# A change to a kernel

A Trainium2 kernel in raw Bass. Each change is traced through the code before it is run; then its result is given, and at the end why.

## The inputs

From the reference program:

~~~python
D_MODEL = 1024
BATCH = 1
SEQ = 1024
DEPTH = 2
GRID_W = 64
CTX_LEN = 256
N_EVEN = (DEPTH + 1) // 2
N_ODD = DEPTH // 2
EPS = 1e-6
ROPE_BASE = 10000.0
BLOCK = 128
F_GROUPS = 4
F_GROUP_DIM = 128
F_WIDTH = F_GROUPS * F_GROUP_DIM
MLA_HEADS = 8
MLA_NOPE = 64
MLA_ROPE = 32
MLA_V = 64
MLA_Q_RANK = 384
MLA_KV_RANK = 256
MLA_WIDTH = MLA_HEADS * MLA_V
MLA_SCALE = 1.0 / math.sqrt(MLA_NOPE + MLA_ROPE)
EVEN_SPLITS = (F_WIDTH, F_WIDTH, MLA_Q_RANK, MLA_KV_RANK, MLA_ROPE, MLA_WIDTH)
EVEN_IN = sum(EVEN_SPLITS)
KV_COL0 = 2 * F_WIDTH + MLA_Q_RANK
KV_COL1 = KV_COL0 + MLA_KV_RANK + MLA_ROPE
EVEN_OUT = F_WIDTH + MLA_WIDTH
GQA_HEADS = 16
GQA_KV_HEADS = 4
GQA_GROUP = GQA_HEADS // GQA_KV_HEADS
GQA_HEAD_DIM = 64
WINDOW = 128
GQA_Q = GQA_HEADS * GQA_HEAD_DIM
GQA_KV = GQA_KV_HEADS * GQA_HEAD_DIM
GQA_WIDTH = GQA_Q
GQA_SCALE = 1.0 / math.sqrt(GQA_HEAD_DIM)
ODD_SPLITS = (GQA_Q, GQA_KV, GQA_KV, GQA_WIDTH)
ODD_IN = sum(ODD_SPLITS)
N_EVEN_2 = (DEPTH + 1) // 2
def setup_inputs(seed=0):
    out = dict(first_inputs(seed))
    for name, value in second_inputs(seed + 1).items():
        if name != "x":
            out[name + "_2"] = value
    return out
def setup_inputs(seed=0):
    import zlib
    import numpy as np
    out = dict(_drawn_inputs(seed))
    spreads = {}
    factors = {'norm_g': 7.305,
     'e_q_norm': 8.0,
     'e_kv_norm': 8.0,
     'o_sink': 8.0,
     'lru_b_a_2': 64.0,
     'lru_b_x_2': 49.539}
    for name, (base, spread) in spreads.items():
        noise = np.random.default_rng([zlib.crc32(name.encode()), seed]).standard_normal(out[name].shape)
        drawn = base * np.exp(spread * noise) if base else spread * noise
        out[name] = __import__('jax').numpy.asarray(drawn.astype(out[name].dtype))
    for name, factor in factors.items():
        out[name] = (out[name] * factor).astype(out[name].dtype)
    return out
~~~

## The kernel

This version passes the check below. Parts that the changes do not touch are left out, as marked.

~~~python
from contextlib import ExitStack
import math
import numpy as np
import concourse.bass as bass
from concourse import mybir
F32 = mybir.dt.float32
F32R = mybir.dt.float32r
BF16 = mybir.dt.bfloat16
U32 = mybir.dt.uint32
ALU = mybir.AluOpType
ACT = mybir.ActivationFunctionType
AX_X = mybir.AxisListType.X
P = 128
D = 1024
KT = D // P
S = 1024
CTX = 256
NL, NCT = S // P, CTX // P
NT = NL + NCT
COLS = S + CTX
EPS = 1e-6
NEG = -1e30
F_G = 4
# ... lines 24 to 42 left out
WSLOT = KT * 512
VA = {"b_mod": 0, "norm_g": 48, "c": 64, "c_ctx": 72, "q_norm": 80, "kv_norm": 83}
NVA = 85
VB = {"pre": 128, "lb": 144, "conv_w": 148, "conv_b": 164, "b_a": 168, "b_x": 172, "lam": 176}
NVB = 52
CB_ID, CB_CAUSAL, CB_QD, CB_KD, CB_GC = 0, 128, 256, 260, 264
# ... lines 49 to 103 left out
        self.own, self.ins, self.sem = own, ins, None
    def then_inc(self, sem, n):
        self.ins.then_inc(sem, n)
        self.own.count[sem.name] = self.own.count.get(sem.name, 0) + n
        self.sem, self.at = sem, self.own.count[sem.name]
        return self
class InOrder:
    def __init__(self, eng, step):
        self.eng, self.step, self.last, self.count = eng, step, None, {}
# ... lines 113 to 121 left out
def build(nc, A, out):
    with ExitStack() as ctx:
        def sb(name, shape, dt=F32):
            return ctx.enter_context(nc.sbuf_tensor(name, shape, dt))
        def sem(name):
            return ctx.enter_context(nc.semaphore(name))
# ... lines 128 to 133 left out
        HT = sb("HT", [P, KT * COLS])
        MIXT = sb("MIXT", [P, KT, COLS])
        W = sb("W", [P, WS, WSLOT])
        WORK = sb("WORK", [P, 18176])
# ... lines 138 to 144 stand in the diff
        SMX = sb("SMX", [P, 48])
        ONES = sb("ONES", [P, P])
        BF = sb("BF", [P, 4 * P], BF16)
        SINK = sb("SINK", [P, GH])
        EPSC = sb("EPSC", [P, 1])
        IDENT = BASE[:, CB_ID:CB_ID + P]
        NEG_MAX, SINK_E, RECIP = SMX[:, 0:16], SM[:, 24:40], SM[:, 40:56]
        SUMS = [SMX[:, 16:32], SMX[:, 32:48]]
        NEG_SINK = SM[:, 8:24]
        ID_BF, WIN_BF, STRICT_BF = BF[:, 0:P], BF[:, P:3 * P], BF[:, 3 * P:4 * P]
        HTv = HT[:, :].rearrange("p (k c) -> p k c", k=KT)
        def work(off, n):
            return WORK[:, off:off + n]
        XIN = [work(0, 1024), work(1024, 1024)]
        YB = [work(2048, 1024), work(3072, 1024)]
        XN = [work(4096, 1024), work(5120, 1024)]
        GB_OF = {b: [work(6144, 1024), work(7168, 1024)] for b in (1, 3, 4)}
        GB_OF[2] = [work(8704, 1024), work(6144, 1024)]
        DIAG_OF = {1: work(8192, 512), 2: work(7680, 512)}
# ... lines 164 to 170 stand in the diff
        X2 = nc.dram_tensor("x2_scratch", [S, D], F32)
        X3 = nc.dram_tensor("x3_scratch", [S, D], F32)
        const_in = sem("const_in")
        rows_in = sem("rows_in")
        tab_in = sem("tab_in")
# ... lines 176 to 181 stand in the diff
        unit_ready = sem("unit_ready")
        ev = {"act": sem("act_evicted"), "dve": sem("dve_evicted")}
        act_step = sem("act_step")
        dve_step = sem("dve_step")
        pool_step = sem("pool_step")
        to_act = sem("to_act")
        to_dve = sem("to_dve")
# ... lines 189 to 198 left out
        layer_done = sem("layer_done")
        zeroed = sem("zeroed")
        diag_ready = sem("diag_ready")
        silu_ready = sem("silu_ready")
        gw_in = sem("gw_in")
        rt_zero = sem("rt_zero")
        stream_out = sem("stream_out")
# ... lines 206 to 218 left out
        units, by_index, n_by = {}, [], {"act": 0, "dve": 0}
# ... lines 220 to 229 left out
        def open_unit(pe, key, by):
            assert key not in units, key
            bank = ring["next"]
            ring["next"] = (bank + 1) % ring["size"]
            n_by[by] += 1
            bank_is_free(pe, bank)
            units[key] = (len(by_index), by, n_by[by], PS[:, bank * 512:(bank + 1) * 512])
            by_index.append(key)
            last_in_bank[bank] = (by, n_by[by])
            return units[key][3]
        def view(eng, key):
            u, _, _, place = units[key]
            eng.wait_ge(unit_ready, u + 1)
            return place
        def take(eng, key, by):
            assert units[key][1] == by, (key, by)
            return view(eng, key)
        def pe_read(eng, key):
            eng.wait_ge(unit_ready, units[key][0] + 1)
        def landed(eng, *keys):
            for key in keys:
                _, b, n, _ = units[key]
                eng.wait_ge(ev[b], n)
        def rows_by_tile(w, c0, c1):
            return w.rearrange("(k p) n -> p k n", p=P)[:, :, c0:c1]
        mod_w = [A["w_mod"][l] for l in range(2)]
        e_in, e_out = A["e_w_in"][0], A["e_w_out"][0]
        o_in, o_out = A["o_w_in"][0], A["o_w_out"][0]
        r_in, r_out = A["even_w_in_2"][0], A["even_w_out_2"][0]
        h_in, h_out = A["odd_w_in_2"][0], A["odd_w_out_2"][0]
# ... lines 260 to 270 stand in the diff
        add("q_a", rows_by_tile(e_in, 1024, 1408))
        add("kv_a", rows_by_tile(e_in, 1408, 1696))
# ... lines 273 to 277 left out
        for name, c0, n in [("g_kv", 1024, 2), ("g_gate", 1536, 4), ("g_q", 0, 4)]:
# ... lines 279 to 283 left out
        for name, c0 in (("r_gate", 1024), ("s_gate", 3072)):
            for m in range(2):
                add(f"{name}{m}", rows_by_tile(r_in, c0 + 256 * m, c0 + 256 * m + 256))
        for name, c0 in (("r_qk", 0), ("r_v", 512), ("s_q", 1536), ("s_k", 2048), ("s_v", 2560)):
# ... lines 288 to 291 left out
        for name, c0 in (("l_x", 2048), ("l_gate", 2560), ("h_gate", 1536), ("h_f", 512), ("h_i", 1024), ("h_q", 0)):
# ... lines 293 to 298 left out
        chunk_at = {name: n for n, (name, _) in enumerate(chunks)}
        def slot_view(n):
            _, src = chunks[n]
            k, w = src.shape[1], src.shape[2]
            return W[:, n % WS, 0:k * w].rearrange("p (k n) -> p k n", k=k)
        def weights(eng, name):
            n = chunk_at[name]
            loads = sum(src is not None for _, src in chunks[n % WS:n + 1:WS])
            eng.wait_ge(w_in[n % WS], 16 * loads)
            return slot_view(n)
# ... lines 309 to 368 left out
        def h_cuts(b, i):
# ... lines 370 to 374 left out
            if t >= 4:
                high = WORK_R[:, second_high[b]:second_high[b] + 4096].rearrange("p (k c) -> p k c", k=KT)
                return [(slice(0, KT), high[:, :, (t - 4) * P:(t - 3) * P])]
            cc = slice((t % 2) * P, (t % 2 + 1) * P)
# ... lines 379 to 384 stand in the diff
        h_before, cuts = {}, 0
        for b, i in bounds:
            if b in h_early:
                h_before[b, i] = cuts
# ... lines 389 to 394 stand in the diff
            def __init__(self, name, jobs, base, wide, bufs, lag):
                self.name, self.jobs, self.base, self.wide, self.bufs, self.lag = name, jobs, base, wide, bufs, lag
# ... lines 397 to 416 left out
        mla.P = [work(3840, 1280), work(5120, 1280)]
        mla.RX = work(16896, 512)
        mla.PT = [work(6400, 1280), work(15616, 1280)]
        gqa.P = [HTv[:, 2 * n:2 * n + 2, 512:1152] for n in range(2)]
# ... lines 421 to 447 left out
        UT = work(0, 5120).rearrange("p (g c) -> p g c", g=F_G)
# ... lines 449 to 461 left out
        SUMT = [work(8192, GH), work(8208, GH)]
# ... lines 463 to 490 left out
        def cols_of(n):
            _, g, kb = blocks[n]
# ... lines 493 to 517 left out
        def heads4(ap, n=4):
            return ap.rearrange("p (h c) -> p h c", h=n)
        block = ctx.enter_context(nc.Block())
        @block.tensor
        def _(pe):
            mm = nc.tensor.matmul
            used = [0]
            def done_with(ins, name):
# ... lines 526 to 531 stand in the diff
                bank = open_unit(pe, key, by)
                src = HTv if src is None else src
# ... lines 534 to 572 left out
            def transposes(key, ins_, by, m=P):
                bank = open_unit(pe, key, by)
# ... lines 575 to 607 stand in the diff
                bank = open_unit(pe, ("gb", l, j, n), "dve")
                finish_unit(mm(bank, ONES[:, :], DIAG_OF[l + 1], start=True, stop=True))
            gate_row.n = 0
            def x_transposes(b, i):
                n = bound_at[b, i]
                pe.wait_ge(xn_done, n + 1)
                x = XN[n % 2]
                for half in range(2):
                    transposes(("xt", b, i, half), [x[:, (4 * half + q) * P:(4 * half + q + 1) * P] for q in range(4)],
                               "act" if half == 0 else "dve")
            def boundary(b, name, first=None, behind=None):
                tiles = [i for bb, i in bounds if bb == b]
                if b == 1:
                    for j in range(2):
                        for n in range(2):
                            gate_row(0, j, n)
                for n, i in enumerate(tiles):
                    pe.wait_ge(mix_low, split_at[b, i] + 1)
                    for half in range(2):
                        bank = open_unit(pe, ("y", b, i, half), "dve" if b < 3 else "act")
                        c = slice(i * P, (i + 1) * P)
                        for k in range(KT):
                            if n == 0:
                                slab_split(f"{name}{half}", k)
                            high, low = HTR[:, k, c], MIXT_R[:, k, c]
                            wh, wl = high_of(f"{name}{half}")[:, k, :], low_of(f"{name}{half}")[:, k, :]
                            mm(bank, high, wh, start=k == 0, stop=False)
                            mm(bank, low, wh, start=False, stop=False)
                            last = mm(bank, high, wl, start=False, stop=k == KT - 1)
                        if i == tiles[-1]:
                            done_with(last, f"{name}{half}")
                            pe.wait_ge(w_used, used[0])
                            pe.sem_inc(unit_ready, 1)
                        else:
                            finish_unit(last)
                    if n == 0 and behind:
                        behind()
                    if n >= 2 and b < 4:
                        x_transposes(b, tiles[n - 2])
                if b < 4:
# ... lines 648 to 660 stand in the diff
                for j in range(att.steps):
                    if j < J:
# ... lines 663 to 692 left out
                    if att in recip_at and 0 <= jj < J and att.jobs[jj][1] == att.heads - 1:
                        t, _ = att.jobs[jj]
                        pe.wait_ge(recip_ready, recip_at[att] + t + 1)
                        for k in range(att.heads // 8):
# ... lines 697 to 721 stand in the diff
            w = weights(pe, "fft")[:, 0, :]
            MS = w[:, 0:2048].rearrange("p (a r c) -> p a r c", a=NL, r=2)
# ... lines 724 to 750 left out
            pe.wait_ge(unit_ready, len(by_index))
# ... lines 752 to 766 left out
            pe.wait_ge(unit_ready, len(by_index))
# ... lines 768 to 888 left out
            def gqa_transposes(p):
                t, _ = pairs[p]
# ... lines 891 to 1142 left out
            pe.sem_inc(layer_done, 1)
            boundary(4, "h_out")
        @block.scalar
        def _(act):
# ... lines 1147 to 1149 left out
            def link(ins):
                ins.then_inc(act_step, 1)
            def from_dve():
                got[0] += 1
                act.wait_ge(to_act, got[0])
            def give(ins):
                ins.then_inc(to_dve, 1)
# ... lines 1157 to 1162 left out
            rows = [
# ... lines 1164 to 1169 left out
                (1, VB["b_x"] - 128, flat(A["lru_b_x_2"], 4)), (1, VB["lam"] - 128, flat(A["lru_lambda_2"], 4)),
            ]
# ... lines 1172 to 1189 stand in the diff
                        ins = f(HTv[:, q, c], bank[:, q * P:(q + 1) * P], ACT.Identity,
                                scale=ASC[:, b, q, j:j + 1], bias=MOD[:, b, q, j:j + 1])
                    else:
                        p = VB["pre"] + 8 * (b - 2) + q
                        ins = f(HTv[:, q, c], bank[:, q * P:(q + 1) * P], ACT.Copy, scale=VC[:, p:p + 1])
                ins.then_inc(ev["act"], 1)
            def y_rows(b, i):
                n = bound_at[b, i]
                for half in range(2):
                    bank = take(act, ("y", b, i, half), "act")
                    f(JUNK_OF[b][:, 0:512], bank, ACT.Square, accum_out=SM[:, 4 + half:5 + half])
                    f(YB[n % 2][:, half * 512:(half + 1) * 512], bank, ACT.Copy).then_inc(ev["act"], 1)
                from_dve()
                give(f(SM[:, 7:8], SM[:, 6:7], ACT.Sqrt, scale=1.0 / D, bias=EPSC[:, :]))
            def split_high(name, slab=None):
                high, was = split[name]
                if was is not None:
                    act.wait_ge(w_used, chunk_at[was] + 1)
                w = weights(act, name)
                m = slab_step[name]
                for k in range(0, KT, m):
                    if slab is None or slab == k:
                        f(high[:, k:k + m, :], w[:, k:k + m, :], ACT.Copy).then_inc(w_high, 1)
            def h_split_high(b, i):
                landed(act, ("xt", b, i, 0), ("xt", b, i, 1))
                for ks, high in h_cuts(b, i):
                    f(high, HTv[:, ks, i * P:(i + 1) * P], ACT.Copy).then_inc(h_high, 1)
            def high_parts(i):
                c = slice(i * P, (i + 1) * P)
                f(HTR[:, :, c], MIXT[:, :, c], ACT.Copy).then_inc(mix_high, 1)
            def boundary(b, first=None):
                tiles = [i for bb, i in bounds if bb == b]
                if b:
                    act.wait_ge(layer_done, closes[b])
                if b in (1, 3, 4):
                    high_parts(tiles[0])
                    for half in range(2):
                        split_high(f"{out_chunks[b]}{half}")
                    high_parts(tiles[1])
                for n, i in enumerate(tiles):
                    if b and n + 2 < len(tiles):
                        if b == 2:
                            landed(act, ("rt", "gqa", tiles[n + 2] - NCT, 0), ("rt", "gqa", tiles[n + 2] - NCT, 1))
                        high_parts(tiles[n + 2])
                    if b >= 3:
                        y_rows(b, i)
                    if b == 2:
                        norm_stat(bound_at[b, i])
                    if b < 4:
                        norm_stat(bound_at[b, i])
                    if n >= 2 and b < 4:
                        x_evict(b, tiles[n - 2])
                    if n >= 3 and b in h_early and tiles[n - 3] in h_early[b]:
                        h_split_high(b, tiles[n - 3])
                    if n == 6 and b in first_half:
                        split_high(first_half[b])
                if b < 4:
                    x_evict(b, tiles[-2])
                    late = [i for i in tiles if b and i not in h_early[b]]
                    if b in (1, 2):
                        for i in late[:-1]:
                            h_split_high(b, i)
                    if first:
                        first()
                    x_evict(b, tiles[-1])
                    if b == 3:
                        pe_read(act, ("xt", b, tiles[-1], 1))
                        for i in late[:-1]:
                            h_split_high(b, i)
                    if b:
                        h_split_high(b, tiles[-1])
            def silu_gate(name, kt0, groups):
                for c0, c1 in groups:
                    for q in range(4):
                        bank = take(act, (name, q, c0), "act")
                        f(MIXT[:, kt0 + q, c0:c1], bank[:, 0:c1 - c0], ACT.Silu).then_inc(ev["act"], 1)
            def copy_unit(key, dst, n, rows=P):
                bank = take(act, key, "act")
                f(dst, bank[0:rows, 0:n] if len(dst.shape) == 2 else bank[0:rows, 0:n].rearrange("p (h c) -> p h c", h=dst.shape[1]),
                  ACT.Copy).then_inc(ev["act"], 1)
# ... lines 1270 to 1286 left out
            def softmax(att, scale):
                def run(j):
                    from_dve()
                    t, h = att.jobs[j]
                    n = n_keys(att, t)
                    f(att.P[j % 2][:, 0:n], score_at(att, j)[:, 0:n], ACT.Exp, bias=NEG_MAX[:, h:h + 1], scale=scale,
# ... lines 1293 to 1298 stand in the diff
                    copy_unit(("f_in", q, c0), UT[:, q, c0:c1], c1 - c0)
            silu_gate("m_gate", 4, TG)
            for n, (tag, ka) in enumerate([("l", k) for k in range(NL)] + [("c", k) for k in range(NCT)]):
# ... lines 1302 to 1304 left out
                for gp in range(2):
                    bank = take(act, ("fp", tag, ka, gp), "act")
                    f(FP[n % 2][:, 2 * gp:2 * gp + 2, :, :].rearrange("p g r c -> p (g r c)"), bank, ACT.Copy).then_inc(ev["act"], 1)
            for n in range(NT + 1):
# ... lines 1309 to 1313 left out
                if n:
# ... lines 1315 to 1319 left out
                    f(KPT[64:96, c], bank[64:96, 256:384], ACT.Copy).then_inc(ev["act"], 1)
# ... lines 1321 to 1332 left out
            act.wait_ge(stream_out, 2)
# ... lines 1334 to 1341 left out
            for n in range(4):
                for g, (c0, c1) in enumerate(TGL):
                    for r in range(2):
                        bank = take(act, ("g_gate", 2 * n + r, c0), "act")
                        f(MIXT[:, 2 * n + r, c0:c1], bank, ACT.Silu).then_inc(ev["act"], 1)
# ... lines 1347 to 1353 left out
            def gqa_weigh(p):
# ... lines 1355 to 1359 left out
                for i in range(2):
                    h = 2 * a + i
                    if has_tail(p):
                        f(gqa.P[p % 2][:, i, 512:640], tail[:, i, :], ACT.Exp, bias=NEG_MAX[:, h:h + 1], scale=G_SCALE,
                          accum_out=SUMT[t % 2][:, h:h + 1])
                    f(gqa.P[p % 2][:, i, 0:512], main[:, i, :], ACT.Exp, bias=NEG_MAX[:, h:h + 1], scale=G_SCALE,
                      accum_out=SUMS[t % 2][:, h:h + 1]).then_inc(pair_weighed, 1)
# ... lines 1367 to 1467 left out
            def lru_gates(ct):
                if ct >= 2:
                    act.wait_ge(lru_done, ct - 1)
                for gate in range(2):
                    b0 = VB["b_a" if gate == 0 else "b_x"] + ct
# ... lines 1473 to 1549 left out
        def _(dve):
            class v:
# ... lines 1552 to 1560 left out
                reciprocal = order.op(nc.vector.reciprocal)
            got = [0]
            def link(ins):
                ins.then_inc(dve_step, 1)
# ... lines 1565 to 1567 left out
            def give(ins):
                ins.then_inc(to_act, 1)
# ... lines 1570 to 1576 stand in the diff
            link(v.tensor_copy(STRICT_BF, STAGE[:, CS_STRICT:CS_STRICT + P]))
            bank = take(dve, "vc", "dve")
# ... lines 1579 to 1600 stand in the diff
                    ins = v.tensor_scalar(DIAG_OF[l + 1][:, q * P:(q + 1) * P], IDENT, MOD[:, l, m, j:j + 1], None, ALU.mult)
                ins.then_inc(diag_ready, 1)
# ... lines 1603 to 1614 left out
            def h_split_low(b, i):
                c = slice(i * P, (i + 1) * P)
                for n, (ks, high) in enumerate(h_cuts(b, i)):
                    dve.wait_ge(h_high, h_before[b, i] + n + 1)
                    v.tensor_tensor(HTR[:, ks, c], HTv[:, ks, c], high, ALU.subtract).then_inc(h_low, 1)
# ... lines 1620 to 1634 stand in the diff
                        ins = v.tensor_scalar(HTv[:, 4 + q, c], bank[:, q * P:(q + 1) * P], ASC[:, b, 4 + q, j:j + 1],
                                              MOD[:, b, 4 + q, j:j + 1], ALU.mult, ALU.add)
                    else:
                        p = VB["pre"] + 8 * (b - 2) + 4 + q
                        ins = v.tensor_scalar(HTv[:, 4 + q, c], bank[:, q * P:(q + 1) * P], VC[:, p:p + 1], None, ALU.mult)
                ins.then_inc(ev["dve"], 1)
            def low_parts(b, i):
                c = slice(i * P, (i + 1) * P)
                dve.wait_ge(mix_high, split_at[b, i] + 1)
                v.tensor_tensor(MIXT_R[:, :, c], MIXT[:, :, c], HTR[:, :, c], ALU.subtract).then_inc(mix_low, 1)
            def boundary(b, behind=None, first=None):
# ... lines 1646 to 1659 left out
                for k, i in enumerate(tiles):
                    if b and k + 2 < len(tiles):
# ... lines 1662 to 1668 stand in the diff
                            c = slice(half * 512, (half + 1) * 512)
                            bank = take(dve, ("y", b, i, half), "dve")
# ... lines 1671 to 1673 left out
                        landed(dve, ("y", b, i, 1))
                        ins = v.tensor_tensor(x, x, YB[n % 2], ALU.add)
# ... lines 1676 to 1682 stand in the diff
                        give(v.tensor_tensor(SM[:, 6:7], SM[:, 4:5], SM[:, 5:6], ALU.add))
                        from_act()
# ... lines 1685 to 1690 left out
                        else:
                            ins.then_inc(xn_done, 1)
# ... lines 1693 to 1714 left out
            def copy_unit(key, dst, n, rows=P):
                bank = take(dve, key, "dve")
                v.tensor_copy(dst, bank[0:rows, 0:n]).then_inc(ev["dve"], 1)
# ... lines 1718 to 1725 left out
            def attention(att, stat, prep, mix0, col0):
                J = len(att.jobs)
                for j in range(att.steps):
# ... lines 1729 to 1732 left out
                    if 0 <= jj < J and jj % 2:
# ... lines 1734 to 1737 left out
                        if att in recip_at and h == att.heads - 1:
# ... lines 1739 to 1741 left out
                            v.tensor_copy(att.RX.rearrange("p (h c) -> p h c", h=n),
                                          RECIP[:, 0:n].unsqueeze(2).to_broadcast([P, n, 64])).then_inc(recip_ready, 1)
# ... lines 1744 to 1751 left out
                    if att in recip_at and 0 <= jj < J and att.jobs[jj][1] == att.heads - 1:
                        t, _ = att.jobs[jj]
                        for k in range(att.heads // 8):
                            into_mix(("rt", att.name, t, k), mix0 + 4 * k, col0 + t * P)
            def into_mix(key, kt0, c):
                bank = take(dve, key, "dve")
                m = MIXT[:, kt0:kt0 + 4, c:c + P]
                v.tensor_tensor(m, m, heads4(bank), ALU.mult).then_inc(ev["dve"], 1)
            def row_max(att, scale):
                def run(j):
# ... lines 1762 to 1764 left out
                    dve.wait_ge(s_ready, att.base + j + 1)
                    link(v.tensor_reduce(SM[:, c:c + 1], score_at(att, j)[:, 0:n], AX_X, ALU.max))
# ... lines 1767 to 1778 stand in the diff
            U = UT[:, :, CTX:].rearrange("p g (a c) -> p g a c", a=8)
            tt = v.tensor_tensor
# ... lines 1781 to 1800 left out
            for tag, ka in [("l", k) for k in range(NL)] + [("c", k) for k in range(NCT)]:
# ... lines 1802 to 1806 left out
                tt(m, m, heads4(bank), ALU.mult).then_inc(ev["dve"], 1)
            C2 = TABL[:, 0:320].rearrange("p (t c) -> p t c", t=NT)
            S2 = TABL[:, 320:640].rearrange("p (t c) -> p t c", t=NT)
            dve.wait_ge(tab_in, 16)
# ... lines 1811 to 1995 left out
            def stick_acc(n):
                a, g, _ = blocks[n]
# ... lines 1998 to 2184 left out
            dve.wait_ge(layer_done, 6)
            boundary(4)
        @block.gpsimd
        def _(pool):
            dma = pool.dma_start
# ... lines 2190 to 2196 stand in the diff
                r = i - NCT if i >= NCT else i
                if b < 2 and table is old:
                    src = A["x"][0] if i >= NCT else A["ctx"][0]
                else:
                    src = out[0] if table is new and b == 4 else table[b][:, :]
                return src[r * P:(r + 1) * P, :]
            def load(n):
                b, i = bounds[n]
                if n >= 2:
                    pool.wait_ge(xn_done, n - 1)
                    if n - 2 in stored:
                        pool.wait_ge(x_out[n % 2], 16 * stored[n - 2])
                dma(XIN[n % 2], rows_of(b, i, old)).then_inc(x_in[n % 2], 16)
# ... lines 2210 to 2215 left out
            def store(n):
                b, i = bounds[n]
                pool.wait_ge(xn_done, n + 1)
                if n in stored:
                    dma(rows_of(b, i, new), XIN[n % 2]).then_inc(x_out[n % 2], 16)
            def log_decays():
# ... lines 2222 to 2224 left out
                pool.wait_ge(layer_done, 5)
                for n in range(NL * NS):
# ... lines 2227 to 2238 left out
                        ins = sub(dd[:, :, hf:size], bb[:, :, hf:size], mid, ALU.subtract)
                    elif s == LEVELS:
                        ins = copy(heads4(d), b)
# ... lines 2242 to 2251 stand in the diff
                    dst, src = {2: (GB_OF[2][1], A["final_g"].rearrange("(a n) -> a n", a=1)),
                                3: (GB_OF[3][1], A["post_norm_w_2"][0:1, :]), 4: (GB_OF[4][0], A["post_norm_w_2"][1:2, :])}[b]
                    dma(dst, src.broadcast_to([P, D])).then_inc(bcast_in, 16)
# ... lines 2255 to 2262 left out
                pool.sem_inc(stream_out, 1)
                if b == 3:
                    pool.wait_ge(layer_done, 4)
                    nc.gpsimd.memset(TABL[:, :], 0.0).then_inc(zeroed, 1)
                    pool.wait_ge(zeroed, 1)
                    for g, name in enumerate(("lru_w_a_2", "lru_w_x_2")):
                        for q in range(8):
                            r = 64 * (q % 2)
                            dma(GW[r:r + 64, 4 * g + q // 2, r:r + 64], A[name][0, q]).then_inc(gw_in, 16)
                    pe_read(pool, ("lg", LT - 1, 1, 1))
                    dma(TABL[:, :], A["t_tabs"][3]).then_inc(tab_in, 16)
# ... lines 2274 to 2281 stand in the diff
                if n >= WS:
                    sp.wait_ge(w_used, n - WS + 1)
                sp.dma_start(slot_view(n), src).then_inc(w_in[n % WS], 16)
# ... lines 2285 to 2304 left out
~~~

## The check

Each version is built for the chip and then run in the instruction-level simulator with its race detector on. The run must end, and the outputs must be finite and agree with the reference within bounds. A version can fail by a data race, a semaphore race, a deadlock, NaN or inf, wrong values, a read of memory that it has not written, or a refusal by the build. The simulator fills memory that was never written with NaN and refuses most reads of bytes that still belong to an earlier tile.

## Change 1, to the kernel above

~~~diff
--- before.py
+++ after.py
@@ -138,7 +138,6 @@
         BASE = sb("BASE", [P, NCB])
         TABL = sb("TABL", [P, TAB])
         VC = sb("VC", [P, 256])
-        SC = sb("SC", [P, KT, 2])
         MOD = sb("MOD", [P, 2, 24, 2])
         ASC = sb("ASC", [P, 2, KT, 2])
         SM = sb("SM", [P, 96])
@@ -164,7 +163,10 @@
         JUNK_OF = {b: work(8704, 1024) for b in range(5)}
         JUNK_OF[2] = work(7680, 1024)
         STAGE = work(9984, NCS)
-        MROW = work(16384, 1024)
+        MROW = [work(16384, 512), work(16896, 512)]
+        SC = work(17408, 256).rearrange("p (k c) -> p k c", k=KT)
+        ROW_SUM = SM[:, 90:92]
+        FIRST_X = [work(o, 1024) for o in (0, 1024, 2048, 3072, 6144, 7168, 10368, 11392, 12416, 13440)]
         RAW = work(9728, 256).rearrange("p (a c) -> p a c", a=2)
         HTR = HT_R[:, :].rearrange("p (k c) -> p k c", k=KT)
         X1 = nc.dram_tensor("x1_scratch", [S, D], F32)
@@ -176,6 +178,10 @@
         bcast_in = sem("bcast_in")
         w_in = [sem(f"w_in{i}") for i in range(WS)]
         w_used = sem("w_used")
+        first_x_in = [sem(f"first_x_in{i}") for i in range(NT)]
+        mod_in = sem("mod_in")
+        sc_zero = sem("sc_zero")
+        h_scaled = {"act": sem("h_scaled_act"), "dve": sem("h_scaled_dve")}
         x_in = [sem(f"x_in{i}") for i in range(2)]
         x_out = [sem(f"x_out{i}") for i in range(2)]
         xn_done = sem("xn_done")
@@ -260,11 +266,9 @@
         chunks = []
         def add(name, src):
             chunks.append((name, src))
-        for m in range(6):
+        for m in range(4):
             add(f"mod0_{m}", rows_by_tile(mod_w[0], 512 * m, 512 * m + 512))
         add("f_gate", rows_by_tile(e_in, 512, 1024))
-        for m in range(6):
-            add(f"mod1_{m}", rows_by_tile(mod_w[1], 512 * m, 512 * m + 512))
         add("f_in", rows_by_tile(e_in, 0, 512))
         add("m_gate", rows_by_tile(e_in, 1696, 2208))
         add("fft", A["t_fft"].rearrange("p (k n) -> p k n", k=1))
@@ -379,6 +383,8 @@
             return [(slice(0, 4), MIXT_R[:, t // 2::2, cc]), (slice(4, KT), HTR[:, t // 2::2, cc])]
         bounds = [(b, i) for b in range(5) for i in (range(NT) if b < 2 else range(NCT, NT))]
         bound_at = {k: n for n, k in enumerate(bounds)}
+        rms_of = lambda n: SM[:, 2 + n % 2:3 + n % 2] if bounds[n][0] else SMX[:, n:n + 1]
+        x_loads = lambda n: (n - NT) // 2 + 1
         closes = {1: 1, 2: 2, 3: 4, 4: 6}
         split_at = {(b, i): n for n, (b, i) in enumerate(k for k in bounds if k[0])}
         h_early = {1: list(range(NCT)), 2: list(range(NCT, NCT + 4)), 3: list(range(NCT, NCT + 4))}
@@ -389,6 +395,11 @@
                 cuts += len(h_cuts(b, i))
         TG = [(0, 256), (256, 768), (768, 1280)]
         TGL = TG[1:]
+        mod_after = {3: 0, 5: 1, 7: 2, 9: 3}
+        late_mods = [(0, 4), (0, 5)] + [(1, m) for m in range(6)]
+        late_mod_after = {("f_gate", u): n for n, u in enumerate((4, 7, 10))}
+        late_mod_after.update({("f_in", u): 3 + n for n, u in enumerate((1, 4, 6, 8, 10))})
+        LATE_MOD = MIXT[:, 4:8, :].rearrange("p k c -> p (k c)")[:, 0:WSLOT].rearrange("p (k n) -> p k n", k=KT)
         def tiles_of(c0, c1):
             return range(c0 // P, c1 // P)
         class Att:
@@ -526,6 +537,10 @@
                 assert chunk_at[name] == used[0], name
                 used[0] += 1
                 return ins.then_inc(w_used, 1)
+            def end_chunk(name):
+                assert chunk_at[name] == used[0], name
+                used[0] += 1
+                pe.sem_inc(w_used, 1)
             def finish_unit(ins):
                 ins.then_inc(unit_ready, 1)
             def project_t(key, w, f, c0, c1, by, k_rows=KT, src=None, m=P):
@@ -575,33 +590,30 @@
                 for n, a in enumerate(ins_):
                     last = nc.tensor.transpose(bank[0:m, n * P:n * P + a.shape[0]], a, IDENT[0:a.shape[0], 0:a.shape[0]])
                 finish_unit(last)
-            def wait_h(b, c0, c1):
-                for i in tiles_of(c0, c1):
-                    landed(pe, ("xt", b, i, 0), ("xt", b, i, 1))
             pe.wait_ge(const_in, 48)
             pe.wait_ge(rows_in, 16 * 13)
             bank = open_unit(pe, "vc", "dve")
             nc.tensor.transpose(bank[:, 0:NVA], RAW[0:NVA, 0, :], IDENT[0:NVA, 0:NVA])
             finish_unit(nc.tensor.transpose(bank[:, 128:128 + NVB], RAW[0:NVB, 1, :], IDENT[0:NVB, 0:NVB]))
-            def modulation(l):
-                if l == 0:
-                    pe.wait_ge(silu_ready, 1)
-                for m in range(7):
-                    if m < 6:
-                        w = weights(pe, f"mod{l}_{m}")
-                        bank = open_unit(pe, ("mod", l, m), "dve")
-                        for k in range(KT):
-                            last = mm(bank[0:2, :], SC[:, k, :], w[:, k, :], start=k == 0, stop=k == KT - 1)
-                        done_with(last, f"mod{l}_{m}")
-                        pe.wait_ge(w_used, used[0])
-                        pe.sem_inc(unit_ready, 1)
-                    if m:
-                        landed(pe, ("mod", l, m - 1))
-                        bank = open_unit(pe, ("modt", l, m - 1), "dve")
-                        r = MROW[0:2, ((m - 1) % 2) * 512:((m - 1) % 2) * 512 + 512]
-                        for f in range(4):
-                            last = nc.tensor.transpose(bank[:, 2 * f:2 * f + 2], r[:, f * P:(f + 1) * P], IDENT[0:2, 0:2])
-                        finish_unit(last)
+            def mod_rows(l, m, w):
+                bank = open_unit(pe, ("mod", l, m), "dve")
+                for k in range(KT):
+                    r = 32 * (k % 4)
+                    last = mm(bank[r:r + 32, :], SC[:, k, :], w[:, k, :], start=k < 4, stop=k >= 4, skip_group_check=True)
+                finish_unit(last)
+            def mod_columns(l, m):
+                landed(pe, ("mod", l, m))
+                bank = open_unit(pe, ("modt", l, m), "dve")
+                for f in range(4):
+                    last = mm(bank[:, 2 * f:2 * f + 2], MROW[m % 2][:, f * P:(f + 1) * P], ROW_SUM, start=True, stop=True)
+                finish_unit(last)
+            def late_mod(name, u):
+                if (name, u) in late_mod_after:
+                    n = late_mod_after[name, u]
+                    pe.wait_ge(mod_in, 16 * (n + 1))
+                    mod_rows(*late_mods[n], LATE_MOD)
+                elif (name, u - 1) in late_mod_after:
+                    mod_columns(*late_mods[late_mod_after[name, u - 1]])
             def gate_row(l, j, n):
                 gate_row.n += 1
                 pe.wait_ge(diag_ready, gate_row.n)
@@ -648,13 +660,6 @@
                     x_transposes(b, tiles[-2])
                     first()
                     x_transposes(b, tiles[-1])
-            def end_chunk(name):
-                assert chunk_at[name] == used[0], name
-                used[0] += 1
-                pe.sem_inc(w_used, 1)
-            def last_use(last, name):
-                assert chunk_at[name] == used[0], name
-                used[0] += 1
             def attention(att, q_ready, operands, values, prep):
                 J = len(att.jobs)
                 set_ring(pe, att.bank0)
@@ -697,25 +702,34 @@
                             transposes(("rt", att.name, t, k),
                                        [att.RX[:, r * P:(r + 1) * P] for r in range(4 * k, 4 * k + 4)], "dve")
                 set_ring(pe, BANKS)
-            modulation(0)
-            for b, i in bounds:
-                if b == 0:
-                    x_transposes(0, i)
+            pe.wait_ge(silu_ready, 1)
+            for i in range(NT):
+                x_transposes(0, i)
+                if i in mod_after:
+                    name = f"mod0_{mod_after[i]}"
+                    mod_rows(0, mod_after[i], weights(pe, name))
+                    pe.wait_ge(unit_ready, len(by_index))
+                    end_chunk(name)
+                if i - 1 in mod_after:
+                    mod_columns(0, mod_after[i - 1])
+            mod_columns(0, 3)
             def gate(name):
                 w = weights(pe, name)
-                for c0, c1 in TG:
+                for g, (c0, c1) in enumerate(TG):
                     if name == "f_gate":
-                        wait_h(0, c0, c1)
+                        for scaled in h_scaled.values():
+                            pe.wait_ge(scaled, g + 1)
                     for f in range(4):
                         project_t((name, f, c0), w, f * P, c0, c1, "act")
+                        late_mod(name, 4 * g + f)
                 pe.wait_ge(unit_ready, len(by_index))
                 end_chunk(name)
             gate("f_gate")
-            modulation(1)
             w = weights(pe, "f_in")
-            for c0, c1 in TG:
+            for g, (c0, c1) in enumerate(TG):
                 for f in range(4):
                     project_t(("f_in", f, c0), w, f * P, c0, c1, "act" if f % 2 else "dve")
+                    late_mod("f_in", 4 * g + f)
             pe.wait_ge(unit_ready, len(by_index))
             end_chunk("f_in")
             gate("m_gate")
@@ -1172,18 +1186,23 @@
             for a, r, src in rows:
                 act.dma_start(RAW[r:r + src.shape[0], a, :], src).then_inc(rows_in, 16)
             landed(act, "vc")
+            act.wait_ge(sc_zero, 1)
             f(SC[:, :, 0], VC[:, VA["c"]:VA["c"] + KT], ACT.Silu)
             f(SC[:, :, 1], VC[:, VA["c_ctx"]:VA["c_ctx"] + KT], ACT.Silu).then_inc(silu_ready, 1)
             def norm_stat(n):
                 if bounds[n][0] == 0:
-                    act.wait_ge(x_in[n % 2], 16 * (n // 2 + 1))
+                    act.wait_ge(first_x_in[n], 16)
                 else:
                     from_dve()
-                link(f(JUNK_OF[bounds[n][0]], XIN[n % 2], ACT.Square, accum_out=SM[:, n % 2:n % 2 + 1]))
-                give(f(SM[:, 2 + n % 2:3 + n % 2], SM[:, n % 2:n % 2 + 1], ACT.Sqrt, scale=1.0 / D, bias=EPSC[:, :]))
+                x = XIN[n % 2] if bounds[n][0] else FIRST_X[n]
+                link(f(JUNK_OF[bounds[n][0]], x, ACT.Square, accum_out=SM[:, n % 2:n % 2 + 1]))
+                give(f(rms_of(n), SM[:, n % 2:n % 2 + 1], ACT.Sqrt, scale=1.0 / D, bias=EPSC[:, :]))
             def x_evict(b, i):
                 c = slice(i * P, (i + 1) * P)
                 bank = take(act, ("xt", b, i, 0), "act")
+                if b == 0:
+                    f(HTv[:, 0:4, c], heads4(bank), ACT.Copy).then_inc(ev["act"], 1)
+                    return
                 for q in range(4):
                     if b < 2:
                         j = 0 if i >= NCT else 1
@@ -1293,6 +1312,12 @@
                       accum_out=SUMS[t % 2][:, h:h + 1]).then_inc(p_ready, 1)
                 return run
             boundary(0)
+            from_dve()
+            for g, (c0, c1) in enumerate(TG):
+                for q in range(4):
+                    ins = f(HTv[:, q, c0:c1], HTv[:, q, c0:c1], ACT.Identity,
+                            scale=ASC[:, 0, q, g == 0:(g == 0) + 1], bias=MOD[:, 0, q, g == 0:(g == 0) + 1])
+                ins.then_inc(h_scaled["act"], 1)
             silu_gate("f_gate", 0, TG)
             for c0, c1 in TG:
                 for q in (1, 3):
@@ -1570,7 +1595,9 @@
             def tell_pe(ins):
                 ins.then_inc(dve_to_pe, 1)
             dve.wait_ge(const_in, 48)
+            v.memset(SC, 0.0).then_inc(sc_zero, 1)
             link(v.memset(ONES[:, :], 1.0))
+            v.tensor_reduce(ROW_SUM, IDENT.rearrange("p (g j) -> p j g", j=32)[:, 0:2, :], AX_X, ALU.add)
             v.memset(EPSC[:, :], EPS)
             v.tensor_copy(ID_BF, IDENT)
             v.tensor_copy(WIN_BF, STAGE[:, CS_WIN:CS_WIN + 2 * P])
@@ -1579,22 +1606,28 @@
             v.tensor_copy(VC[:, 0:NVA], bank[:, 0:NVA])
             v.tensor_copy(VC[:, 128:128 + NVB], bank[:, 128:128 + NVB]).then_inc(ev["dve"], 1)
             dve.wait_ge(ev["dve"], 1)
-            def modulation(l):
-                for m in range(7):
-                    if m < 6:
-                        if m >= 2:
-                            pe_read(dve, ("modt", l, m - 2))
-                        bank = take(dve, ("mod", l, m), "dve")
-                        v.tensor_copy(MROW[0:2, (m % 2) * 512:(m % 2) * 512 + 512], bank[0:2, :]).then_inc(ev["dve"], 1)
-                    if m:
-                        bank = take(dve, ("modt", l, m - 1), "dve")
-                        b0 = VA["b_mod"] + 24 * l + 4 * (m - 1)
-                        v.tensor_tensor(MOD[:, l, 4 * (m - 1):4 * m, :], bank[:, 0:8].rearrange("p (m j) -> p m j", j=2),
-                                        VC[:, b0:b0 + 4].unsqueeze(2).to_broadcast([P, 4, 2]), ALU.add).then_inc(ev["dve"], 1)
-                landed(dve, ("modt", l, 5))
+            def mod_rows(l, m):
+                if (l, m) in late_mods[2:]:
+                    pe_read(dve, ("modt",) + late_mods[late_mods.index((l, m)) - 2])
+                elif m >= 2:
+                    pe_read(dve, ("modt", 0, m - 2))
+                bank = take(dve, ("mod", l, m), "dve")
+                v.tensor_copy(MROW[m % 2], bank).then_inc(ev["dve"], 1)
+            def mod_columns(l, m):
+                bank = take(dve, ("modt", l, m), "dve")
+                b0 = VA["b_mod"] + 24 * l + 4 * m
+                v.tensor_tensor(MOD[:, l, 4 * m:4 * m + 4, :], bank[:, 0:8].rearrange("p (m j) -> p m j", j=2),
+                                VC[:, b0:b0 + 4].unsqueeze(2).to_broadcast([P, 4, 2]), ALU.add).then_inc(ev["dve"], 1)
+            def scales(l):
+                landed(dve, ("modt", l, 3))
                 g0 = VA["norm_g"] + 8 * l
-                link(v.scalar_tensor_tensor(ASC[:, l, :, :], MOD[:, l, 8:16, :], 1.0,
-                                            VC[:, g0:g0 + 8].unsqueeze(2).to_broadcast([P, 8, 2]), ALU.add, ALU.mult))
+                return v.scalar_tensor_tensor(ASC[:, l, :, :], MOD[:, l, 8:16, :], 1.0,
+                                              VC[:, g0:g0 + 8].unsqueeze(2).to_broadcast([P, 8, 2]), ALU.add, ALU.mult)
+            def late_mod(name, u):
+                if (name, u) in late_mod_after:
+                    mod_rows(*late_mods[late_mod_after[name, u]])
+                elif (name, u - 1) in late_mod_after:
+                    mod_columns(*late_mods[late_mod_after[name, u - 1]])
             def gate_diagonal(l, j, n):
                 for q in range(4):
                     m = 16 + 4 * n + q
@@ -1620,15 +1653,19 @@
             def norm_rows(b, i):
                 n = bound_at[b, i]
                 from_act()
-                link(v.reciprocal(SM[:, 84:85], SM[:, 2 + n % 2:3 + n % 2]))
+                link(v.reciprocal(SM[:, 84:85], rms_of(n)))
                 if n >= 2:
                     pb, pi = bounds[n - 2]
                     if pb < 4:
                         pe_read(dve, ("xt", pb, pi, 1))
-                v.tensor_scalar(XN[n % 2], XIN[n % 2], SM[:, 84:85], None, ALU.mult).then_inc(xn_done, 1)
+                x = XIN[n % 2] if b else FIRST_X[n]
+                v.tensor_scalar(XN[n % 2], x, SM[:, 84:85], None, ALU.mult).then_inc(xn_done, 1)
             def x_evict(b, i):
                 c = slice(i * P, (i + 1) * P)
                 bank = take(dve, ("xt", b, i, 1), "dve")
+                if b == 0:
+                    v.tensor_copy(HTv[:, 4:8, c], heads4(bank)).then_inc(ev["dve"], 1)
+                    return
                 for q in range(4):
                     if b < 2:
                         j = 0 if i >= NCT else 1
@@ -1662,7 +1699,7 @@
                         low_parts(b, tiles[k + 2])
                     n = bound_at[b, i]
                     x = XIN[n % 2]
-                    dve.wait_ge(x_in[n % 2], 16 * (n // 2 + 1))
+                    dve.wait_ge(x_in[n % 2], 16 * x_loads(n))
                     if b in (1, 2):
                         g = GB[0 if i >= NCT else 1]
                         for half in range(2):
@@ -1676,7 +1713,7 @@
                         give(ins)
                         if b == 2:
                             from_act()
-                            link(v.reciprocal(SM[:, 85:86], SM[:, 2 + n % 2:3 + n % 2]))
+                            link(v.reciprocal(SM[:, 85:86], rms_of(n)))
                             give(v.scalar_tensor_tensor(x, x, SM[:, 85:86], GB[1], ALU.mult, ALU.mult))
                     elif b > 2:
                         landed(dve, ("y", b, i, 1))
@@ -1767,12 +1804,33 @@
                     neg = NEG_MAX[:, h:h + 1]
                     give(v.tensor_scalar(neg, SM[:, c:c + 1], -scale, None, ALU.mult))
                 return run
-            modulation(0)
-            boundary(0)
-            modulation(1)
-            for c0, c1 in TG:
-                for q in (0, 2):
-                    copy_unit(("f_in", q, c0), UT[:, q, c0:c1], c1 - c0)
+            for i in range(NT + 2):
+                if i < NT:
+                    dve.wait_ge(first_x_in[i], 16)
+                    norm_rows(0, i)
+                if i < 2:
+                    continue
+                x_evict(0, i - 2)
+                if i - 2 in mod_after:
+                    mod_rows(0, mod_after[i - 2])
+                if i - 3 in mod_after:
+                    mod_columns(0, mod_after[i - 3])
+            mod_columns(0, 3)
+            give(scales(0))
+            for g, (c0, c1) in enumerate(TG):
+                for q in range(4, KT):
+                    ins = v.tensor_scalar(HTv[:, q, c0:c1], HTv[:, q, c0:c1], ASC[:, 0, q, g == 0:(g == 0) + 1],
+                                          MOD[:, 0, q, g == 0:(g == 0) + 1], ALU.mult, ALU.add)
+                ins.then_inc(h_scaled["dve"], 1)
+            for u in range(12):
+                late_mod("f_gate", u)
+            for g, (c0, c1) in enumerate(TG):
+                for q in range(4):
+                    if q % 2 == 0:
+                        copy_unit(("f_in", q, c0), UT[:, q, c0:c1], c1 - c0)
+                    late_mod("f_in", 4 * g + q)
+            landed(dve, ("modt", 1, 5))
+            link(scales(1))
             for c0, c1 in TG:
                 for q in range(4):
                     landed(dve, ("f_in", q, c0))
@@ -2190,7 +2248,6 @@
             dma(BASE[:, :], A["t_base"]).then_inc(const_in, 16)
             dma(STAGE, A["t_stage"]).then_inc(const_in, 16)
             dma(SINK[:, :], A["o_sink"].broadcast_to([P, GH])).then_inc(const_in, 16)
-            dma(TABL[:, :], A["t_tabs"][0]).then_inc(tab_in, 16)
             old = {0: None, 1: None, 2: X1, 3: X2, 4: X3}
             new = {1: X1, 2: X2, 3: X3, 4: out}
             def rows_of(b, i, table):
@@ -2242,10 +2299,18 @@
                     else:
                         ins = sub(heads4(d), b[:, :, P - 1:P].to_broadcast([P, HH, P]), b, ALU.subtract)
                     ins.then_inc(diff_ready, 1)
-            for b in range(5):
+            for i in range(NT):
+                dma(FIRST_X[i], rows_of(0, i, old)).then_inc(first_x_in[i], 16)
+            dma(TABL[:, :], A["t_tabs"][0]).then_inc(tab_in, 16)
+            pe_read(pool, ("f_gate", 0, 0))
+            for n, (l, m) in enumerate(late_mods):
+                if n:
+                    pe_read(pool, ("mod",) + late_mods[n - 1])
+                dma(LATE_MOD, rows_by_tile(mod_w[l], 512 * m, 512 * m + 512)).then_inc(mod_in, 16)
+            pool.sem_inc(stream_out, 1)
+            for b in range(1, 5):
                 ns = [n for n, (bb, _) in enumerate(bounds) if bb == b]
-                if b:
-                    pool.wait_ge(layer_done, closes[b])
+                pool.wait_ge(layer_done, closes[b])
                 if b in (1, 2):
                     dma(TABL[:, :], A["t_tabs"][b]).then_inc(tab_in, 16)
                 if b >= 2:
@@ -2274,8 +2339,6 @@
                     log_decays()
         @block.sync
         def _(sp):
-            sp.wait_ge(const_in, 48)
-            sp.wait_ge(rows_in, 16 * 13)
             for n, (name, src) in enumerate(chunks):
                 if src is None:
                     continue
~~~

### Trace

1. Hunks in diff order.
- SC moves from its own tensor to `work(17408, 256)`, 32 columns per k. MROW becomes two full 128-row tiles at 16384 and 16896. ROW_SUM takes SM 90:92. FIRST_X has ten 1024-wide tiles in WORK.
- New semaphores: 10 `first_x_in`, `mod_in`, `sc_zero`, two `h_scaled`.
- The chunk list loses mod0_4, mod0_5 and mod1_0..5.
- `rms_of`, `x_loads`, `mod_after`, `late_mods` and `LATE_MOD` (in MIXT 4:8) are added.
- PE: `end_chunk` moves; `wait_h` and `last_use` go; `mod_rows`/`mod_columns` are new and interleaved with the transposes, f_gate and f_in.
- ACT: wait on `sc_zero`; b=0 evicts unscaled; a scaling pass follows `boundary(0)`.
- DVE: SC memset, ROW_SUM, new modulation helpers, and a flat loop replacing `boundary(0)`.
- Pool: loads FIRST_X, then TABL, then the late mod weights, with an explicit `stream_out`; its loop starts at b=1. SP drops its first waits.

2. WORK layout. FIRST_X covers 0..4096, 6144..8192 and 10368..14464. XN is 4096..6144, DIAG 8192..8704, JUNK 8704..9728, RAW 9728..9984, STAGE from 9984. STAGE stays clear if NCS ≤ 384. The printed users are WIN (256) and STRICT (128), 384 in all, though NCS itself is left out. MROW ends at 17408 and SC at 17664, below 18176. The tiles listed here do not overlap at that size.

3. Modulation arithmetic. `r = 32 * (k % 4)` puts k=0,4 in rows 0..31 and k=3,7 in rows 96..127, with `start=k < 4`. Could a later start wipe another quadrant's partial sum? The Trainium skill's PSUM page says a first_mm clears bits over the bank × the quadrants written, so k=1 leaves quadrant 0's bits set and k=4 accumulates. All 128 rows × 512 columns are written before `v.tensor_copy(MROW[m % 2], bank)`. The lhsT has 32 columns: 2 are silu values and 30 come from `v.memset(SC, 0.0)`, so no NaN enters.

4. ROW_SUM. IDENT viewed as p j g, summed over g, gives 1 where p%32 == j for j=0,1. The product of MROW columns (as lhsT) with it sums rows j, 32+j, 64+j and 96+j, which is the whole K sum. Output is [128, 2], placed at 2f. Each f starts afresh on disjoint columns and nothing accumulates, so repeated starts keep the data. ROW_SUM is written long before `landed(pe, ("mod", l, m))` can pass.

5. SC ordering. ACT waits `sc_zero` before writing columns 0 and 1, and PE waits `silu_ready`. The memset precedes both writes.

6. Eviction counts need PE opens and DVE increments in one order. PE's dve units: vc, xt0..xt3, mod0, xt4, modt0, xt5, mod1, xt6, modt1, xt7, mod2, xt8, modt2, xt9, mod3, modt3. DVE at i=5 evicts 3 then mod0; at i=6 evicts 4 then modt0; at i=11 evicts 9 then mod3; then modt3. The orders are identical.

7. Deadlock in that loop? DVE's norm 5 needs PE's xt3, issued before mod0. PE's modt0 needs DVE's mod0 copy at i=5, and that trip's norm 5 is already satisfiable. Norm 8 needs xt6; with an eight-bank ring its second half reuses mod0's bank, emptied at i=5. No cycle. BANKS is left out; eight is the hardware count.

8. Late units. f_gate u=4,7,10 carry (0,4), (0,5), (1,0), with columns at 5, 8, 11. f_in u=1,4,6,8,10 carry (1,1)..(1,5), with columns at 2,5,7,9,11. On DVE in f_in: copy q0, rows at u=1, copy q2, columns at u=2; PE opens f=0, mod, f=2, modt. Trip u=4: copy, rows on both. u=10: copy f=2, then (1,5); u=11: columns. They match.
MROW reuse: (1,0) waits on modt (0,4), same parity; (0,4) waits on modt (0,2); (1,1) waits on (0,5). Each reader is covered.

9. LATE_MOD. 4096 columns of the 5120 in MIXT 4:8. f_gate writes MIXT 0:4 only. m_gate writes 4:8 after its own unit, which PE issues after mod (1,5). Pool's load n waits for mod n-1's unit, and PE waits `mod_in` 16(n+1). Only one load is in flight, so the count is exact. Pool first waits on f_gate's first unit, which needs only `h_scaled`. It closes without a cycle.

10. Scaling pass. DVE's `give(scales(0))` follows `landed(dve, ("modt", 0, 3))`, so MOD 0:16 is complete; ACT has one `from_dve()`. Group 0 (0..256) is ctx and uses j=1, the others j=0, as the old evict did. ACT reads HT q 0..3 that ACT wrote, DVE reads 4..7 that DVE wrote. Both engines issue through InOrder wrappers whose bodies are partly left out; the class records each op's semaphore and count. PE waits both `h_scaled` at g+1 for g=0,1,2, replacing `wait_h`. Late writes to MOD touch 16:24 or l=1, disjoint from ACT's reads.

11. FIRST_X under UT (0..5120). f_in copies into UT happen after PE passed `h_scaled["dve"]`, which follows every norm_rows, and each norm follows ACT's Square through `from_act`. XN was read by PE's own earlier transposes. DVE and ACT writes are both ordered.

12. Counts. x_loads(10)=1, x_loads(11)=1, x_loads(12)=2, matching XIN loads beginning at b=1. RMS for b=0 sits in SMX 0..9, one column each, so ACT running ahead of DVE overwrites nothing; for b=0 SM 0/1 and JUNK are ACT's alone. `stream_out` reaches 1 after the late loads and 2 in b=1, as `act.wait_ge(stream_out, 2)` needs. TABL's first load still feeds `tab_in` 16.

13. Chunks. Eight names go; slot and load counts are computed from `chunks`. PE consumes mod0_0..3, f_gate, f_in in list order, so `end_chunk`'s assertion holds. `pe.wait_ge(unit_ready, len(by_index))` precedes each release. SP's dropped waits guarded no bytes of W. Whether left-out lines still call `wait_h` or `last_use`, or fix a W slot by number, cannot be seen.

14. Operand legality. Output starts at 0/32/64/96 with 32 columns are permitted column tiles. DVE takes one PSUM input. Fourteen semaphores are added against the 256 on the core, of which some are reserved. SBUF use shrinks by SC.

15. Weighing. No printed line yields a fault. The riskiest new access is the late weight DMA into MIXT 4:8, closed by `pe_read(pool, ("mod",) + late_mods[n - 1])` together with the `mod_in` wait. The next is the quadrant accumulation, closed by the zero-region rule. The forecast is that the version passes; residual risk lies in the left-out lines.

Verdict before the run: it passes the check (chance of passing: 82 in 100).

### Result

The version passed the check. It also gave the right result on a Trainium2 chip.

## Why change 1 passed

A near version failed with a data race:

~~~text
RaceCondition: Single-core race (core 0)
WRITE(SM) without proper synchronization with prior op READ(SM) which is DVE instruction #10, but this WRITE is only synchronized with DVE instructions through #9.
Prior Instruction I-21702 : DVE Reciprocal wait:S[dve_evicted]>=1 out=[dt.float32@SM_set+84:[[96, 128], [1, 1]]] in=[dt.float32@SM_set+2:[[96, 128], [1, 1]]]  update:S[dve_step]++1
Current Instruction I-16700 : ACT Activation wait:S[act_step]>=4 out=[dt.float32@SM_set+2:[[96, 128], [1, 1]]] in=[dt.float32@SM_set:[[96, 128], [1, 1]], dt.float32@EPSC_set:[[1, 128], [1, 1]], 0.0009765625, 0] func=ActivationFunctionType.Sqrt  update:S[to_dve]++1
~~~

From that version to this one:

~~~diff
--- before.py
+++ after.py
@@ -384,4 +384,5 @@
         bounds = [(b, i) for b in range(5) for i in (range(NT) if b < 2 else range(NCT, NT))]
         bound_at = {k: n for n, k in enumerate(bounds)}
+        rms_of = lambda n: SM[:, 2 + n % 2:3 + n % 2] if bounds[n][0] else SMX[:, n:n + 1]
         x_loads = lambda n: (n - NT) // 2 + 1
         closes = {1: 1, 2: 2, 3: 4, 4: 6}
@@ -1196,5 +1197,5 @@
                 x = XIN[n % 2] if bounds[n][0] else FIRST_X[n]
                 link(f(JUNK_OF[bounds[n][0]], x, ACT.Square, accum_out=SM[:, n % 2:n % 2 + 1]))
-                give(f(SM[:, 2 + n % 2:3 + n % 2], SM[:, n % 2:n % 2 + 1], ACT.Sqrt, scale=1.0 / D, bias=EPSC[:, :]))
+                give(f(rms_of(n), SM[:, n % 2:n % 2 + 1], ACT.Sqrt, scale=1.0 / D, bias=EPSC[:, :]))
             def x_evict(b, i):
                 c = slice(i * P, (i + 1) * P)
@@ -1653,5 +1654,5 @@
                 n = bound_at[b, i]
                 from_act()
-                link(v.reciprocal(SM[:, 84:85], SM[:, 2 + n % 2:3 + n % 2]))
+                link(v.reciprocal(SM[:, 84:85], rms_of(n)))
                 if n >= 2:
                     pb, pi = bounds[n - 2]
@@ -1713,5 +1714,5 @@
                         if b == 2:
                             from_act()
-                            link(v.reciprocal(SM[:, 85:86], SM[:, 2 + n % 2:3 + n % 2]))
+                            link(v.reciprocal(SM[:, 85:86], rms_of(n)))
                             give(v.scalar_tensor_tensor(x, x, SM[:, 85:86], GB[1], ALU.mult, ALU.mult))
                     elif b > 2:
~~~

In change 1 the b=0 tiles load into ten separate `FIRST_X` buffers, so ACT waits only `act.wait_ge(first_x_in[n], 16)`. Before, ACT waited on `x_in[n % 2]`, and the pool load behind it waited `xn_done` to reach n - 1. That chain ordered DVE's norm of tile n - 2 before ACT's Sqrt of tile n. The change removes it.

The line that keeps it right is `rms_of = lambda n: ... if bounds[n][0] else SMX[:, n:n + 1]`. Tiles 0 to 9 each get their own column, so an early Sqrt meets no unread value. `SM[:, n % 2:n % 2 + 1]` may still alternate, since for the b=0 tiles only ACT touches it.

The near version wrote `SM[:, 2 + n % 2:3 + n % 2]`. Its message names a DVE Reciprocal reading `SM_set+2` as DVE instruction #10. Nine printed DVE ops precede the first reciprocal, so #10 is tile 0's. The ACT Sqrt writing the same column is likely tile 2's: ACT calls `norm_stat` for tile 2 before its first `x_evict`, so its last sync with DVE is through #9, matching the end of the `vc` copies.

The rule comes from the message: a write must be synchronized with the prior read on the other engine. For later tiles ACT's last eviction covers only tile n - 3, one short.

The trace in hindsight. The forecast was right. Step 12 decided it: "one column each, so ACT running ahead of DVE overwrites nothing" is what the near run confirms. It did not name the removed `x_in` to `xn_done` chain, and step 15 ranked the weight DMA and the quadrant sums above this place.

Step 9 is false in "which needs only `h_scaled`": the first f_gate unit also needs `w = weights(pe, name)` and a free bank. Its no-cycle conclusion stands.

The other recounted numbers hold: layout, unit order, 14 semaphores, 8 chunks, `x_loads`. The pass settles the doubts on `NCS`, `wait_h`, `last_use` and fixed slots. Step 2 rested on the left-out `NCS`, step 7 on `BANKS`, step 10 on the partly printed InOrder class, step 13 on unseen callers.

To carry over. When a change gives each load its own buffer and semaphore, list the orders that the old buffer-reuse wait also supplied, and check every small alternating column between two engines, here the rms value, for a write that can now overtake its reader.
